# A change to a kernel

A Trainium2 kernel in Tile. Each change is traced through the code before it is run; then its result is given, and at the end why.

## The inputs

From the reference program:

~~~python
D_MODEL = 1024
BATCH = 1
SEQ = 1024
DEPTH = 1
GRID_W = 64
CTX_LEN = 256
EPS = 1e-6
CONV_W = 4
N_BRANCH = 3
S5_WIDTH = D_MODEL // 2
S5_GROUP = 16
S5_GROUPS = S5_WIDTH // S5_GROUP
S5_STATE = 64
M2_HEAD_DIM = 64
M2_INNER = D_MODEL
M2_HEADS = M2_INNER // M2_HEAD_DIM
M2_GROUPS = 4
M2_HPG = M2_HEADS // M2_GROUPS
M2_STATE = 64
M2_CHUNK = 128
M2_CONV_DIM = M2_INNER + 2 * M2_GROUPS * M2_STATE
LRU_WIDTH = D_MODEL // 2
LRU_BLOCKS = 8
LRU_BLOCK = LRU_WIDTH // LRU_BLOCKS
LRU_C = 8.0
N_EXPERTS = 16
CAPACITY = 2
D_EXPERT = D_MODEL
D_IN = S5_WIDTH + M2_INNER + M2_CONV_DIM + 2 * M2_HEADS + 2 * LRU_WIDTH + N_BRANCH * D_MODEL
kernel_name = 'hybrid_s5_ssd_rglru_ecmoe_diffusion'
~~~

The reference program's inputs, by name, type and shape:

~~~text
x: float32 [1, 1024, 1024]
c: float32 [1, 1024]
ctx: float32 [1, 256, 1024]
c_ctx: float32 [1024]
w_mod: float32 [1, 1024, 6144]
b_mod: float32 [1, 6144]
norm1_g: float32 [1, 1024]
norm2_g: float32 [1, 1024]
w_in: float32 [1, 1024, 7200]
s5_lam_re: float32 [1, 2, 32, 64]
s5_lam_im: float32 [1, 2, 32, 64]
s5_log_step: float32 [1, 2, 32]
s5_b_re: float32 [1, 2, 32, 64, 16]
s5_b_im: float32 [1, 2, 32, 64, 16]
s5_c_re: float32 [1, 2, 32, 16, 64]
s5_c_im: float32 [1, 2, 32, 16, 64]
s5_d: float32 [1, 512]
s5_w_glu: float32 [1, 512, 2048]
m2_conv_w: float32 [1, 4, 1536]
m2_conv_b: float32 [1, 1536]
m2_dt_bias: float32 [1, 2, 16]
m2_a_log: float32 [1, 2, 16]
m2_d: float32 [1, 16]
m2_norm_g: float32 [1, 1024]
m2_w_out: float32 [1, 1024, 1024]
lru_conv_w: float32 [1, 4, 512]
lru_conv_b: float32 [1, 512]
lru_w_a: float32 [1, 2, 8, 64, 64]
lru_b_a: float32 [1, 2, 512]
lru_w_x: float32 [1, 2, 8, 64, 64]
lru_b_x: float32 [1, 2, 512]
lru_lam: float32 [1, 2, 512]
lru_w_out: float32 [1, 512, 1024]
w_o: float32 [1, 1024, 1024]
moe_w_router: float32 [1, 1024, 16]
moe_w1: float32 [1, 16, 1024, 1024]
moe_w3: float32 [1, 16, 1024, 1024]
moe_w2: float32 [1, 16, 1024, 1024]
final_norm_g: float32 [1024]
~~~

## The kernel

This version passes the check below. Parts that the changes do not touch are left out, as marked.

~~~python
import math
from contextlib import ExitStack
import concourse.bass as bass
import concourse.tile as tile
from concourse import mybir
from concourse._compat import with_exitstack
F32 = mybir.dt.float32
F32R = mybir.dt.float32r
U32 = mybir.dt.uint32
I32 = mybir.dt.int32
AF = mybir.ActivationFunctionType
ALU = mybir.AluOpType
AX = mybir.AxisListType
PSUM = bass.MemoryType.PSUM
DRAM = bass.MemoryType.DRAM
P = 128
D = 1024
KC = 8
S = 1024
SC = 256
ST = S + SC
# ... lines 22 to 31 left out
OFF_U, OFF_Z, OFF_XBC, OFF_DT, OFF_XL, OFF_GL, OFF_G = 0, 512, 1536, 3072, 3104, 3616, 4128
def dap(t, off, dims):
    return bass.AP(tensor=t.tensor, offset=t.offset + off, ap=[list(d) for d in dims])
@with_exitstack
def backbone(ctx: ExitStack, tc: tile.TileContext, I, out, dbg=None, stop=None):
    nc = tc.nc
    V, A, G, T, Y = nc.vector, nc.scalar, nc.gpsimd, nc.tensor, nc.sync
    def emit(name, t, dt=F32):
        if dbg is None:
            return
        shape = tuple(t.shape)
        o = nc.dram_tensor("dbg_" + name, shape, dt, kind="ExternalOutput").ap()
        Y.dma_start(o, t)
        dbg.append("dbg_" + name)
    cp = ctx.enter_context(tc.tile_pool(name="const", bufs=1))
    dr = ctx.enter_context(tc.tile_pool(name="dram", bufs=1, space=DRAM))
# ... lines 48 to 52 left out
    def bank(name):
        return bankh[0](name)
    def pbank(name):
        return psp.tile([P, 512], F32, tag="pp", name=name, bufs=3)
    ident = cp.tile([P, P], F32, name="ident")
    jp = cp.tile([P, P], F32, name="jp")
    G.iota(jp, pattern=[[1, P]], base=0, channel_multiplier=-1, allow_small_or_imprecise_dtypes=True)
    V.tensor_scalar(ident, jp, 0.0, None, op0=ALU.is_equal)
    mle = cp.tile([P, P], F32, name="mle")
    V.tensor_scalar(mle, jp, 0.0, None, op0=ALU.is_ge)
    mge = cp.tile([P, P], F32, name="mge")
    V.tensor_scalar(mge, jp, 0.0, None, op0=ALU.is_le)
# ... lines 65 to 77 left out
    ccols = cp.tile([P, 64], F32, name="ccols")
    with tc.tile_pool(name="pq", bufs=1, reuse_waits="tile") as pq:
# ... lines 80 to 83 left out
        for nm, src, n in (("b_mod", I["b_mod"], 48), ("n1g", I["norm1_g"], 8), ("m2g", I["m2_norm_g"], 8),
                           ("m2cb", I["m2_conv_b"], 12), ("lcb", I["lru_conv_b"], 4),                            ("lba", I["lru_b_a"], 8), ("lbx", I["lru_b_x"], 8), ("llam", I["lru_lam"], 8)):
            Y.dma_start(prow[at:at + n, :], dap(src, 0, [[P, n], [1, P]]))
# ... lines 87 to 89 left out
        Y.dma_start(crow[0:48, :], dap(I["m2_conv_w"], 0, [[P, 48], [1, P]]))
        Y.dma_start(crow[48:64, :], dap(I["lru_conv_w"], 0, [[P, 16], [1, P]]))
        pb = bank("pb_par")
        T.transpose(pb[:, 0:P], prow, ident)
        T.transpose(pb[:, P:P + 64], crow, ident[:64, :64])
        V.tensor_copy(pcols, pb[:, 0:P])
        V.tensor_copy(ccols, pb[:, P:P + 64])
    def pc(nm, k):
        return pcols[:, PC[nm] + k:PC[nm] + k + 1]
    with tc.tile_pool(name="p0", bufs=1, reuse_waits="tile") as p0:
        craw = p0.tile([P, KC, 2], F32, name="craw")
        Y.dma_start(craw[:, :, 0], dap(I["c"], 0, [[KC, P], [1, KC]]))
        Y.dma_start(craw[:, :, 1], dap(I["c_ctx"], 0, [[KC, P], [1, KC]]))
        scc = cp.tile([P, KC, 2], F32, name="scc")
        A.activation(scc, craw, AF.Silu)
        ss = p0.tile([P, 10], F32, name="ss")
# ... lines 106 to 112 stand in the diff
            jk = p0.tile([P, D], mybir.dt.bfloat16, tag="jk", name=f"jk{i}", bufs=1)
            A.activation(jk, xt, AF.Square, accum_out=ss[:, i:i + 1])
            v = p0.tile([P, 4], F32, tag="v", name=f"v{i}", bufs=3)
            V.tensor_scalar(v[:, 0:1], ss[:, i:i + 1], 1.0 / D, EPS, op0=ALU.mult, op1=ALU.add)
            A.activation(v[:, 1:2], v[:, 0:1], AF.Sqrt)
# ... lines 118 to 120 left out
            V.tensor_scalar(v[:, 3:4], v[:, 3:4], -0.5, 1.5, op0=ALU.mult, op1=ALU.add)
            V.tensor_mul(v[:, 2:3], v[:, 2:3], v[:, 3:4])
            V.tensor_scalar(xt, xt, v[:, 2:3], None, op0=ALU.mult)
            for h in range(2):
                tb = bank(f"xtb{i}_{h}")
                for q in range(4):
                    T.transpose(tb[:, q * P:(q + 1) * P], xt[:, (4 * h + q) * P:(4 * h + q + 1) * P], ident)
                for q in range(4):
                    k = 4 * h + q
                    dst = xhT[k][:, i * P:(i + 1) * P]
                    if q % 2 == 0:
                        A.copy(dst, tb[:, q * P:(q + 1) * P])
# ... lines 133 to 164 left out
    def load_w(src, ld, col, m, nk, nm):
        with tc.high_priority(offset=WPRI):
            raw = wp.tile([P, nk, m], F32, tag="raw", name="raw_" + nm, bufs=3)
            Y.dma_start(raw, dap(src, col, [[ld, P], [P * ld, nk], [1, m]]))
# ... lines 169 to 173 left out
    def mm3(ps, wh, wl, xh, xl, nk, first=True, last=True):
        for k in range(nk):
            T.matmul(ps, wh(k), xh(k), start=(first and k == 0), stop=False)
            T.matmul(ps, wh(k), xl(k), start=False, stop=False)
            T.matmul(ps, wl(k), xh(k), start=False, stop=(last and k == nk - 1))
    def proj(col, m, joint, nm, evac):
        hi, lo = load_w(I["w_in"], 7200, col, m, KC, nm)
        chunks = [(0, 512, hxh, hxl, 0), (512, 512, hxh, hxl, 512)]
        if joint:
            chunks.append((1024, 256, hch, hcl, 0))
        for (t0, n, xh, xl, s0) in chunks:
            ps = pbank(f"pj_{nm}_{t0}")
            mm3(ps[:m, :n], lambda k: hi[:, k, :], lambda k: lo[:, k, :], lambda k: xh[:, k, s0:s0 + n], lambda k: xl[:, k, s0:s0 + n], KC)
# ... lines 187 to 199 stand in the diff
        NT = 19
        lam = p1.tile([P, 2, 32], F32, name="lam")
        pl = bank("pl")
        for e, nm in enumerate(("s5_lam_re", "s5_lam_im")):
            ln = p1.tile([32, 2, 64], F32, tag="ln", name=f"ln{e}", bufs=2)
            Y.dma_start(ln, dap(I[nm], 0, [[64, 32], [2048, 2], [1, 64]]))
            T.transpose(pl[:, e * 32:(e + 1) * 32], ln.rearrange("g d p -> g (d p)"), ident[:32, :32])
        V.tensor_copy(lam, pl[:, 0:64].rearrange("p (e g) -> p e g", e=2))
        step = p1.tile([P, 32], F32, name="step")
        for d in range(2):
            Y.dma_start(step[64 * d:64 * d + 64, :], dap(I["s5_log_step"], 32 * d, [[0, 64], [1, 32]]))
        A.activation(step, step, AF.Exp)
        arai = p1.tile([P, 2, 32], F32, name="arai")
        V.tensor_mul(arai, lam, step[:, None, :].to_broadcast([P, 2, 32]))
        a8 = p1.tile([P, 2, 32], F32, name="a8")
        V.tensor_scalar(a8, arai, 8.0, None, op0=ALU.mult)
        nA = p1.tile([P, NT], F32, name="nA")
        io = lambda t, st, n, b: G.iota(t, pattern=[[st, n]], base=b, channel_multiplier=0, allow_small_or_imprecise_dtypes=True)
# ... lines 218 to 225 stand in the diff
        io(nJ[0:64, 0:32], -1, 32, 31)
        io(nJ[64:128, 0:32], 1, 32, 0)
        io(nJ[0:64, 32:160], 1, 128, 0)
        io(nJ[64:128, 32:160], -1, 128, 127)
        pidx = p1.tile([64, 4], F32, name="pidx")
        G.iota(pidx[:, 0:1], pattern=[[1, 1]], base=0, channel_multiplier=1, allow_small_or_imprecise_dtypes=True)
        par = p1.tile([64, 2], F32, name="par")
        for q, b in enumerate((16.0, 32.0, 48.0)):
# ... lines 234 to 236 left out
        V.tensor_scalar(par[:, 0:1], par[:, 1:2], -1.0, 1.0, op0=ALU.mult, op1=ALU.add)
        eye16 = p1.tile([64, 16], F32, name="eye16")
        V.reduce_sum(eye16, ident[0:64, 0:64].rearrange("p (g o) -> p o g", o=16), axis=AX.X)
        d16 = p1.tile([64, 8], F32, name="d16")
        Y.dma_start(d16, dap(I["s5_d"], 0, [[1, 64], [64, 8]]))
        def sincos(ang, tmp, co, si):
            V.tensor_scalar(tmp, ang, INV_2PI, MAGIC, op0=ALU.mult, op1=ALU.add)
            V.tensor_scalar(tmp, tmp, MAGIC, None, op0=ALU.subtract)
            V.scalar_tensor_tensor(ang, tmp, -RC1, ang, op0=ALU.mult, op1=ALU.add)
            V.scalar_tensor_tensor(ang, tmp, -RC2, ang, op0=ALU.mult, op1=ALU.add)
            V.tensor_scalar(ang, ang, -math.pi, math.pi, op0=ALU.max, op1=ALU.min)
            A.activation(si, ang, AF.Sin)
            A.activation(tmp, ang, AF.Sin, scale=0.5)
            A.activation(tmp, tmp, AF.Square)
            V.tensor_scalar(co, tmp, -2.0, 1.0, op0=ALU.mult, op1=ALU.add)
        pw = p1.tile([P, 2, 32, NT], F32, name="pw")
# ... lines 253 to 259 stand in the diff
            nb = nA[:, None, :].to_broadcast(shp)
            V.tensor_mul(ang, arai[:, 1, :, None].to_broadcast(shp), nb)
            V.tensor_mul(mag, arai[:, 0, :, None].to_broadcast(shp), nb)
            A.activation(mag, mag, AF.Exp)
            sincos(ang, tmp, pw[:, 0], pw[:, 1])
            V.tensor_mul(pw[:, 0], pw[:, 0], mag)
            V.tensor_mul(pw[:, 1], pw[:, 1], mag)
            den = q4("den", 256).rearrange("p (a g) -> p a g", a=8)
# ... lines 268 to 283 left out
            Bn = [q4(f"Bn{e}", 512).rearrange("p (g i) -> p g i", i=16) for e in range(2)]
            for e, nm in enumerate(("s5_b_re", "s5_b_im")):
                for d in range(2):
                    Y.dma_start(Bn[e][64 * d:64 * d + 64], dap(I[nm], 32768 * d, [[16, 64], [1024, 32], [1, 16]]))
# ... lines 288 to 298 left out
            for e, nm in enumerate(("s5_c_re", "s5_c_im")):
                cb_ = bank(f"cb{e}")
                for b in range(4):
                    ct_ = p1.tile([P, 2, 64], F32, tag="ln", name=f"cld{e}{b}", bufs=2)
                    Y.dma_start(ct_, dap(I[nm], b * P * 64, [[64, P], [32768, 2], [1, 64]]))
# ... lines 304 to 311 stand in the diff
                if t0 < S:
                    h = t0 // 512
                    A.copy(u[:, :, 32 + h:160:2], ps.rearrange("p (t w) -> p t w", w=64))
# ... lines 315 to 321 stand in the diff
            ctile, half = divmod(hb, 2)
            g0 = 4 * hb
            gsl = slice(g0, g0 + 4)
            t5 = lambda nm, n=640: p1.tile([P, n], F32, tag="tt", name=f"{nm}{hb}", bufs=4)
            sh3 = [P, 4, 160]
            ang = t5("ra").rearrange("p (g c) -> p g c", g=4)
            tmp = t5("rt").rearrange("p (g c) -> p g c", g=4)
            co = p1.tile(sh3, F32, tag="co", name=f"co{hb}", bufs=S5B["co"])
            si = p1.tile(sh3, F32, tag="si", name=f"si{hb}", bufs=S5B["si"])
            V.tensor_mul(ang, a8[:, 1, gsl, None].to_broadcast(sh3), nJ[:, None, :].to_broadcast(sh3))
            sincos(ang, tmp, co, si)
            mc = p1.tile([P, 4, 32], F32, tag="mc", name=f"mc{hb}", bufs=1)
            V.tensor_mul(mc, a8[:, 0, gsl, None].to_broadcast([P, 4, 32]), nJ[:, None, 0:32].to_broadcast([P, 4, 32]))
            A.activation(mc, mc, AF.Exp)
            V.tensor_mul(co[:, :, 0:32], co[:, :, 0:32], mc)
            V.tensor_mul(si[:, :, 0:32], si[:, :, 0:32], mc)
            rho = p1.tile([P, 4, P], F32, tag="rho", name=f"rho{hb}", bufs=S5B["rho"])
            r8 = p1.tile([P, 4], F32, tag="r8", name=f"r8{hb}", bufs=2)
            A.activation(r8, a8[:, 0, gsl], AF.Exp)
# ... lines 341 to 375 left out
            G.tensor_mul(vg(tg), c_i, gr)
            G.tensor_add(Gt[:, 1], Gt[:, 1], tg)
            kf = bank(f"kf{hb}")
            kb = bank(f"kb{hb}")
            for jj in range(2):
                for e in range(2):
                    g = 2 * jj + e
                    lh = lambda h, q: cB[h, 2 * q, g0 + 2 * jj:g0 + 2 * jj + 2, :].rearrange("p g i -> p (g i)")
                    r = slice(32 * jj, 32 * jj + 32)
                    for q in range(2):
                        T.matmul(kf[r, e * 128:e * 128 + 128], lh(slice(0, 64), q), Gt[0:64, q, g, 0:128], start=(q == 0), stop=(q == 1))
                        T.matmul(kb[r, e * 144:e * 144 + 144], lh(slice(64, 128), q), Gt[64:128, q, g, :], start=(q == 0), stop=(q == 1))
            rsb = p1.tile([64, 240], F32, tag="rsb", name=f"rsb{hb}", bufs=2)
            for e in range(2):
                for o, src in ((slice(0, 112), kb[0:64, e * 144 + 32:e * 144 + 144]), (slice(112, 240), kf[0:64, e * 128:e * 128 + 128]),
                               (slice(112, 128), kb[0:64, e * 144:e * 144 + 16])):
                    if e == 0 and o.stop != 128:
                        V.tensor_scalar(rsb[:, o], src, par[:, 0:1], None, op0=ALU.mult)
                    else:
                        V.scalar_tensor_tensor(rsb[:, o], src, par[:, e:e + 1], rsb[:, o], op0=ALU.mult, op1=ALU.add)
# ... lines 396 to 413 stand in the diff
                    T.matmul(cx[:, e, g, :], Pm[:, e, g, :], U[:, g * 160:g * 160 + 32], start=True, stop=True)
            fin = p1.tile([P, 2, 4], F32, tag="fin", name=f"fin{hb}", bufs=2)
            ta = p1.tile([P, 2, 4, 32], F32, tag="ta", name=f"ta{hb}", bufs=1)
            wr, wi = co[:, :, 0:32], si[:, :, 0:32]
# ... lines 418 to 426 left out
            for e in range(2):
                vp = bank(f"vp{hb}_{e}").rearrange("p (g c) -> p g c", g=4)
                for g in range(4):
                    T.matmul(vp[0:64, g, :], Pm[:, e, g, 0:64], U[:, g * 160 + 31:g * 160 + 159], start=True, stop=True)
                    T.matmul(vp[64:128, g, :], Pm[:, e, g, 64:128], U[:, g * 160 + 33:g * 160 + 161], start=True, stop=True)
# ... lines 432 to 443 left out
            for e in range(2):
# ... lines 445 to 447 left out
                V.tensor_tensor_scan(w[0:64, :], rf[0:64, :], w[0:64, :], 0.0, op0=ALU.mult, op1=ALU.add)
                V.tensor_tensor_scan(w[64:128, ::-1], rf[64:128, ::-1], w[64:128, ::-1], 0.0, op0=ALU.mult, op1=ALU.add)
            E2 = [t5("ea"), t5("eb")]
# ... lines 451 to 454 left out
            V.tensor_mul(v3(tw), v3(W[1]), cx_)
            V.scalar_tensor_tensor(E2[1][:, 0:512], E2[1][:, 0:512], -1.0, tw[:, 0:512], op0=ALU.mult, op1=ALU.subtract)
            yp = bank(f"yp{hb}").rearrange("p (g c) -> p g c", g=4)
            for g in range(4):
# ... lines 459 to 476 stand in the diff
            def ev(ps, t0, n):
                o = 2 + t0 if t0 < S else 1029
                A.copy(xp[:, o:o + n], ps[:, :n])
            proj(col, P, True, nm, ev)
            ac = p1.tile([P, 1283], F32, tag="ac", name="ac_" + nm, bufs=3)
            A.activation(ac, xp[:, 0:1283], AF.Identity, bias=bias, scale=wcol(0))
            for k in range(1, 4):
# ... lines 484 to 511 stand in the diff
                A.activation(dtT[:, t0:t0 + n], ps[:32, :n], AF.Identity, bias=dtb)
            proj(OFF_DT, 32, True, "dt", dt_ev)
            pd = bank("pd")
            for c in range(10):
                T.transpose(pd[:, c * 32:c * 32 + 32], dtT[:, c * P:(c + 1) * P], ident[:32, :32])
# ... lines 517 to 520 left out
        for ctile in range(4):
            u_proj(ctile)
        dt_task()
        for hb in range(8):
            if hb < 7:
                s5_tab(hb + 1)
            s5_dat(hb)
            n = 3 if hb < 4 else 2
            for _ in range(n):
# ... lines 530 to 533 left out
    if dbg is not None:
        emit("s5", s5_dram)
    cstack.close()
    def softplus(x, n, pool, nm):
        t = [pool.tile([P, n], F32, tag=f"sp{q}", name=f"sp{q}_{nm}", bufs=1) for q in range(3)]
        A.activation(t[0], x, AF.Abs)
        A.activation(t[0], t[0], AF.Exp, scale=-1.0)
        V.tensor_scalar(t[1], t[0], 2.0, None, op0=ALU.add)
# ... lines 542 to 545 left out
        for q in (13, 11, 9, 7, 5, 3):
            V.scalar_tensor_tensor(t[2], t[2], 1.0 / q, t[1], op0=ALU.add, op1=ALU.mult)
        V.scalar_tensor_tensor(t[2], t[2], 1.0, t[0], op0=ALU.add, op1=ALU.mult)
        V.tensor_scalar(t[1], x, 0.0, None, op0=ALU.max)
# ... lines 550 to 557 stand in the diff
        softplus(dt, 320, p2, "d")
        dtv = dt.rearrange("p (c d h) -> p c d h", c=10, d=2)
        arow = p2.tile([P, 32], F32, name="arow")
        Y.dma_start(arow, dap(I["m2_a_log"], 0, [[0, P], [1, 32]]))
        A.activation(arow, arow, AF.Exp)
        la = p2.tile(n3, F32, name="la")
        V.scalar_tensor_tensor(la.rearrange("p c d h -> p c (d h)"), dt.rearrange("p (c e) -> p c e", c=10), -1.0,
                               arow[:, None, :].to_broadcast([P, 10, 32]), op0=ALU.mult, op1=ALU.mult)
        lf = la.rearrange("p c d h -> p (c d h)")
        pA = bank("pA")
# ... lines 568 to 604 stand in the diff
        ssum = p2.tile([P, S], F32, name="ssum")
        cf = lambda k: (8, 9)[k] if k < 2 else k - 2
        cb = lambda k: (9, 8)[k] if k < 2 else 9 - k
        def states():
            Sp = None
            v16 = lambda t: t.rearrange("p (h e) -> p h e", h=16)
            for k in range(9):
# ... lines 612 to 618 stand in the diff
                        T.matmul(st[g // 2][64 * d:64 * d + 64, (g % 2) * 256:(g % 2 + 1) * 256],
                                 xk[:, D + 64 * g:D + 64 * g + 64], xd[:, 256 * g:256 * g + 256], start=True, stop=True)
                Sn = p2.tile([P, D], F32, tag="Sn", name=f"Sn{k}", bufs=2)
                if k > 0:
                    V.tensor_mul(v16(Sn), v16(Sp), decS[:, k, :, None].to_broadcast([P, 16, 64]))
                for q in range(2):
                    sl = slice(q * 512, (q + 1) * 512)
                    if k == 0:
                        V.tensor_copy(Sn[:, sl], st[q])
# ... lines 628 to 660 stand in the diff
            V.tensor_mul(CB[:, 0], pcb[:, 0:P], mle)
            V.tensor_mul(CB[:, 1], pcb[:, 0:P], mge)
            for d in range(2):
                for h in range(4):
                    V.tensor_scalar(rowb[:, d, h], rowb[:, d, h], XA[:, c, d, 4 * g + h:4 * g + h + 1], 0.0, op0=ALU.subtract, op1=ALU.min)
            A.activation(rowb, rowb, AF.Exp)
            for d in range(2):
                for h in range(4):
                    V.scalar_tensor_tensor(rowb[:, d, h], rowb[:, d, h], dtv[:, c, d, 4 * g + h:4 * g + h + 1], CB[:, d], op0=ALU.mult, op1=ALU.mult)
            G.tensor_mul(dec, dec, Cd[:, None, :].to_broadcast([P, 4, P]))
            if c % 4 == 0:
                for t in range(2):
                    yps[t] = bank(f"yps{g}{c}{t}")
            for t in range(2):
# ... lines 675 to 701 stand in the diff
                for q in range(2):
                    wm = p2.tile([P, 1024], F32, tag="wm2", name=f"wm{half}{j}{q}", bufs=2)
                    Y.dma_start(wm, dap(I["w_mod"], j * 6 * D + 2 * D + half * 2 * D + q * D, [[KC * 6 * D, P], [1, 1024]]))
                    for n in range(2):
                        r = 32 * (2 * q + n)
                        T.matmul(pm[r:r + 1, :], scc[:, j, 0:1], wm[:, n * 512:(n + 1) * 512], start=(j == 0), stop=(j == KC - 1))
            for n in range(4):
                mr = p2.tile([P, 512], F32, tag="mr", name=f"mr{half}{n}", bufs=1)
                r = slice(32 * n, 32 * n + 1)
                Y.dma_start(mr[r], dap(I["b_mod"], 2 * D + half * 2 * D + n * 512, [[1, 1], [1, 512]]))
                V.tensor_add(mr[r], mr[r], pm[r, :])
                Y.dma_start(dap(modd, half * 2 * D + n * 512, [[1, 1], [1, 512]]), mr[r])
# ... lines 714 to 724 left out
        rbc = p2.tile([P, S], F32, tag="xd", name="rbc", bufs=2)
        for h in range(2):
            pr_ = bank(f"rb{h}")
            T.matmul(pr_, ones, ssum[:, h * 512:(h + 1) * 512], start=True, stop=True)
            sl = rbc[:, h * 512:(h + 1) * 512]
            V.tensor_scalar(sl, pr_, 1.0 / D, EPS, op0=ALU.mult, op1=ALU.add)
        A.activation(rbc, rbc, AF.Sqrt)
# ... lines 732 to 738 stand in the diff
    mgd = [dr.tile([KC, P, S], F32, name=f"mgd{i}") for i in range(2)]
    mstack = ExitStack()
    def load_y(pool, src, n, scale=None):
        hi, lo = [], []
        for k in range(n):
            raw = pool.tile([P, S], F32, tag="mg", name="yraw", bufs=2)
            Y.dma_start(raw, src[k])
            if scale is not None:
                V.tensor_scalar(raw, raw, scale(k), None, op0=ALU.mult)
# ... lines 748 to 751 left out
            hi.append(a)
            lo.append(b)
        return hi, lo
    def sigm(pool, ps, nm):
# ... lines 756 to 764 stand in the diff
            if prev is not None:
                Y.dma_start(mg, prev[d])
            for h in range(2):
                sl = slice(h * 512, (h + 1) * 512)
                po = []
                for q, (wh, wl) in enumerate(ws):
                    ps = bank(f"bo{nm}{d}{h}{q}")
                    mm3(ps, lambda k: wh[:, k, :], lambda k: wl[:, k, :], lambda k: hi[k][:, sl], lambda k: lo[k][:, sl], n)
                    po.append(ps)
                pg = pbank(f"bg{nm}{d}{h}")
                mm3(pg, lambda k: gw[0][:, k, :], lambda k: gw[1][:, k, :], lambda k: hxh[:, k, sl], lambda k: hxl[:, k, sl], KC)
                with tc.high_priority(offset=WPRI):
                    sg = sigm(pool, pg, "sgg")
                    if len(po) == 2:
                        s2 = sigm(pool, po[1], "sgl")
                        V.tensor_mul(s2, s2, po[0])
                        V.tensor_mul(mg[:, sl], s2, sg)
                    else:
                        if rbc is not None:
                            G.tensor_mul(sg, sg, rbc[:, sl])
                        V.tensor_mul(sg, sg, po[0])
                        V.tensor_add(mg[:, sl], mg[:, sl], sg)
            done(d, mg)
    with tc.tile_pool(name="p3a", bufs=1, reuse_waits="tile") as p3a:
        lsp = p3a.tile([P, 8], F32, name="lsp")
        V.tensor_scalar(lsp, pcols[:, PC["llam"]:PC["llam"] + 8], -1.0, None, op0=ALU.mult)
        softplus(lsp, 8, p3a, "l")
        lsc = p3a.tile([P, 2, 8], F32, name="lsc")
        V.tensor_scalar(lsc[:, 0], lsp, -8.0, None, op0=ALU.mult)
# ... lines 794 to 800 stand in the diff
            G.memset(lw, 0.0)
            for e, nm in enumerate(("lru_w_a", "lru_w_x")):
                for hh in range(2):
                    Y.dma_start(lw[64 * hh:64 * hh + 64, e, :, 64 * hh:64 * hh + 64],
                                dap(I[nm], (2 * t + hh) * 4096, [[64, 64], [8 * 4096, 2], [1, 64]]))
# ... lines 806 to 813 stand in the diff
                a, q = lt("la"), lt("lq")
                A.activation(a, r, AF.Exp, scale=lsc[:, 0, 4 * d + t:4 * d + t + 1])
                A.activation(r, r, AF.Tanh, scale=lsc[:, 1, 4 * d + t:4 * d + t + 1])
                V.tensor_mul(q, a, a)
                V.scalar_tensor_tensor(q, q, 1.0, r, op0=ALU.add, op1=ALU.mult)
                A.activation(q, q, AF.Sqrt)
# ... lines 820 to 845 stand in the diff
        a = mp.tile([P, S], F32R, name=f"mhi{d}")
        b = mp.tile([P, S], F32R, name=f"mlo{d}")
        A.copy(a, mg)
        V.tensor_sub(b, mg, a.bitcast(F32))
        ms.append((a, b))
        if dbg is not None:
            emit(f"merged{d}", mg)
    with tc.tile_pool(name="p3c", bufs=1, reuse_waits="tile") as p3c:
        branch(p3c, lru_dram, 4, I["lru_w_out"], D, 2, "l", mgd[1], mdone)
    hstack.close()
    wstack.close()
    accd = dr.tile([S, D], F32, name="accd")
    h2d = dr.tile([S, D], F32, name="h2d")
    rp = ctx.enter_context(tc.tile_pool(name="rp", bufs=1, reuse_waits="tile"))
    affT = rp.tile([16, S], F32, name="affT")
    def rstd_of(ssq, v):
        V.tensor_scalar(v[:, 0:1], ssq, 1.0 / D, EPS, op0=ALU.mult, op1=ALU.add)
# ... lines 863 to 869 left out
    with tc.tile_pool(name="p4", bufs=1, reuse_waits="tile") as p4:
# ... lines 871 to 881 left out
        bc = {}
        for nm, r in (("m2", 0), ("m3", 1), ("m4", 2)):
            t = p4.tile([P, D], F32, name="bc_" + nm)
# ... lines 885 to 891 left out
        for i in range(8):
# ... lines 893 to 901 left out
                    V.tensor_mul(xr[:, sl], ps, bc["m2"][:, sl])
# ... lines 903 to 927 left out
            lt = bank(f"lt{i}")
# ... lines 929 to 952 left out
    with tc.tile_pool(name="p5", bufs=1, reuse_waits="tile") as p5:
# ... lines 954 to 1000 left out
        def stage_b(e, hid):
            X = tsplit(hid, f"h{e}")
            py = [psp5.tile([P, 512], F32, tag="py", name=f"py_{e}{n}", bufs=2) for n in range(2)]
            mm_e(py, X, I["moe_w2"], e, "w2")
            ys = p5.tile([P, D], F32, tag="ysm", name=f"ysm{e}", bufs=2)
# ... lines 1006 to 1013 left out
        prev = None
        for e in range(16):
# ... lines 1016 to 1018 left out
            prev = (e, hid)
# ... lines 1020 to 1031 left out
def build(inputs, dbg=None, stop=None):
# ... lines 1033 to 1035 left out
    arrays, I = {}, {}
    for name in _INS:
        a = np.ascontiguousarray(inputs[name])
        arrays[f"in_{name}_dram"] = a
        I[name] = nc.dram_tensor(f"in_{name}_dram", a.shape, mybir.dt.from_np(a.dtype), kind="ExternalInput").ap()
    out = nc.dram_tensor("out_0_dram", (1, S, D), F32, kind="ExternalOutput").ap()
    with tile.TileContext(nc) as tc:
        backbone(tc, I, out, dbg=dbg, stop=stop)
# ... lines 1044 to 1049 left out
~~~

## The check

Each version is built for the chip and then run in the instruction-level simulator with its race detector on. The run must end, and the outputs must be finite and agree with the reference within bounds. A version can fail by a data race, a semaphore race, a deadlock, NaN or inf, wrong values, a read of memory that it has not written, or a refusal by the build. The simulator fills memory that was never written with NaN and refuses most reads of bytes that still belong to an earlier tile. Tile gives a tile its slot at its first write; tiles of one tag take their slots in the order in which the code first writes them, while other ready work may be reordered; a deadlock over slots is found when the kernel is built.

## Change 1, to the kernel above

~~~diff
--- before.py
+++ after.py
@@ -106,7 +106,7 @@
         xhT = [p0.tile([P, ST], F32, name=f"xhT{k}") for k in range(KC)]
         xts = []
         for i in range(10):
-            xt = p0.tile([P, D], F32, tag="xt", name=f"xt{i}", bufs=6)
+            xt = p0.tile([P, D], F32, tag="xt", name=f"xt{i}", bufs=5)
             src = I["x"] if i < 8 else I["ctx"]
             Y.dma_start(xt, dap(src, (i % 8) * P * D, [[D, P], [1, D]]))
             xts.append(xt)
@@ -187,13 +187,14 @@
             with tc.high_priority(offset=WPRI):
                 evac(ps, t0, n)
     s5_dram = dr.tile([4, P, S], F32, name="s5_dram")
-    xcd = [dr.tile([P, ST], F32, name=f"xcd{t}") for t in range(4)]
+    xcd = [dr.tile([P, 1283], F32, name=f"xcd{t}") for t in range(4)]
     gld = [dr.tile([P, S], F32, name=f"gld{t}") for t in range(4)]
-    xbcd = [dr.tile([P, ST], F32, name=f"xbcd{t}") for t in range(12)]
+    xbcd = [dr.tile([P, 2, S], F32, name=f"xbcd{t}") for t in range(4)]
+    bcd = [dr.tile([P, 2, S], F32, name=f"bcd{t}") for t in range(4)]
     dt = cp.tile([P, 320], F32, name="dt")
-    xtd = dr.tile([10, P, 1280], F32, name="xtd")
-    entd = dr.tile([8, P, D], F32, name="entd")
-    szd = dr.tile([8, P, S], F32, name="szd")
+    xed = dr.tile([10, P, 4, 512], F32, name="xed")
+    btd = dr.tile([10, P, 256], F32, name="btd")
+    szd = [dr.tile([P, 2, S], F32, name=f"szd{t}") for t in range(4)]
     dtb = cp.tile([32, 1], F32, name="dtb")
     Y.dma_start(dtb, dap(I["m2_dt_bias"], 0, [[1, 32], [1, 1]]))
     with tc.tile_pool(name="p1", bufs=1, reuse_waits="tile") as p1:
@@ -218,8 +219,8 @@
         io(nA[0:64, 0:9], 1, 9, 0)
         io(nA[64:128, 0:1], 1, 1, 0)
         io(nA[64:128, 1:9], -1, 8, 8)
-        io(nA[0:64, 9:17], -1, 8, 7)
-        io(nA[64:128, 9:17], 1, 8, 0)
+        io(nA[0:64, 9:17], 1, 8, 0)
+        io(nA[64:128, 9:17], -1, 8, 7)
         io(nA[:, 17:18], 1, 1, 1)
         io(nA[:, 18:19], 1, 1, 8)
         nJ = p1.tile([P, 160], F32, name="nJ")
@@ -253,7 +254,7 @@
         if True:
             shp = [P, 32, NT]
             q5 = lambda nm, n: p1.tile([P, 640], F32, tag="tt", name=nm, bufs=4)[:, 0:n]
-            q4 = lambda nm, n: p1.tile([P, 512], F32, tag="td", name=nm, bufs=6)[:, 0:n]
+            q4 = lambda nm, n: p1.tile([P, 512], F32, tag="td", name=nm, bufs=5)[:, 0:n]
             ang = q5("ang", 32 * NT).rearrange("p (g b) -> p g b", b=NT)
             mag = q5("mag", 32 * NT).rearrange("p (g b) -> p g b", b=NT)
             tmp = q5("tmp", 32 * NT).rearrange("p (g b) -> p g b", b=NT)
@@ -304,8 +305,8 @@
                     T.transpose(cb_[:, b * P:(b + 1) * P], ct_.rearrange("r d p -> r (d p)"), ident)
                 V.tensor_copy(Cn[:, e], cb_)
         Cv = Cn.rearrange("p e (g o) -> p e g o", o=16)
-        ud = [dr.tile([P, 8, 160], F32, name=f"ud{c}") for c in range(4)]
-        yd = [dr.tile([P, 8, P], F32, name=f"yd{c}") for c in range(4)]
+        ud = [dr.tile([P, 640], F32, name=f"ud{c}") for c in range(8)]
+        yd = [dr.tile([P, 4, P], F32, name=f"yd{c}") for c in range(8)]
         def u_proj(ctile):
             u = p1.tile([P, 8, 160], F32, tag="ac", name=f"ush{ctile}", bufs=3)
             def ev(ps, t0, n):
@@ -315,7 +316,8 @@
                 else:
                     A.copy(u[:, :, 0:32], ps[:, :n].rearrange("p (c t) -> p t c", t=8))
             proj(OFF_U + ctile * P, P, True, f"u{ctile}", ev)
-            Y.dma_start(ud[ctile], u)
+            for g in range(8):
+                Y.dma_start(dap(ud[2 * ctile + g // 4], (g % 4) * 160 + 7 * 16 * 640, [[640, 16], [-16 * 640, 8], [1, 160]]), u[16 * g:16 * g + 16])
         rd = [dr.tile([64, 240], F32, name=f"rd{h}") for h in range(8)]
         st5 = {}
         def s5_tab(hb):
@@ -396,18 +398,16 @@
             V.scalar_tensor_tensor(rsb[:, 112:128], eye16, d16[:, hb:hb + 1], rsb[:, 112:128], op0=ALU.mult, op1=ALU.add)
             Y.dma_start(rd[hb], rsb)
             M = p1.tile([P, 4, P], F32, tag="M", name=f"M{hb}", bufs=S5B["M"])
-            for s in range(8):
-                Y.dma_start(M[16 * s:16 * s + 16], dap(rd[hb], (7 - s) * 16, [[240, 16], [16 * 240, 4], [1, P]]))
+            for g in range(4):
+                Y.dma_start(M[:, g, :], dap(rd[hb], g * 3840, [[16, 8], [240, 16], [1, P]]))
             st5[hb] = (co, si, rho, Pm, Gt, M)
         def s5_dat(hb):
             ctile, half = divmod(hb, 2)
-            t5 = lambda nm, n=512: p1.tile([P, n], F32, tag="td", name=f"{nm}{hb}", bufs=6)
+            t5 = lambda nm, n=512: p1.tile([P, n], F32, tag="td", name=f"{nm}{hb}", bufs=5)
             co, si, rho, Pm, Gt, M = st5.pop(hb)
             U = p1.tile([P, 641], F32, tag="U", name=f"U{hb}", bufs=2)
             G.memset(U[:, 640:641], 0.0)
-            for s in range(8):
-                Y.dma_start(U[16 * s:16 * s + 16, 0:640].rearrange("i (g c) -> i g c", g=4),
-                            dap(ud[ctile], (half * 64 * 8 + s) * 160, [[1280, 16], [16 * 1280, 4], [1, 160]]))
+            Y.dma_start(U[:, 0:640], ud[hb])
             cx = bank(f"cx{hb}").rearrange("p (e g c) -> p e g c", e=4, g=4)
             for e in range(2):
                 for g in range(4):
@@ -459,18 +459,18 @@
                 T.matmul(yp[:, g, :], M[:, g, :], U[:, g * 160 + 32:g * 160 + 160], start=True, stop=False)
                 T.matmul(yp[:, g, :], Gt[:, 0, g, 16:144], v3(E2[0])[:, g, :], start=False, stop=False)
                 T.matmul(yp[:, g, :], Gt[:, 1, g, 16:144], v3(E2[1])[:, g, :], start=False, stop=True)
-            ys = p1.tile([P, 4, P], F32, tag="td", name=f"ys{hb}", bufs=6)
+            ys = p1.tile([P, 4, P], F32, tag="td", name=f"ys{hb}", bufs=5)
             A.copy(ys, yp)
-            for s in range(8):
-                Y.dma_start(dap(yd[ctile], (half * 64 * 8 + s) * P, [[8 * P, 16], [16 * 8 * P, 4], [1, P]]), ys[16 * s:16 * s + 16])
+            Y.dma_start(yd[hb], ys)
             if half == 1:
                 yl = p1.tile([P, 8, P], F32, tag="ac", name=f"yl{ctile}", bufs=3)
-                Y.dma_start(yl, yd[ctile])
+                for g in range(8):
+                    Y.dma_start(yl[16 * g:16 * g + 16], dap(yd[2 * ctile + g // 4], (g % 4) * P, [[512, 16], [16 * 512, 8], [1, P]]))
                 yn = p1.tile([P, S], F32, tag="ac", name=f"yn{ctile}", bufs=3)
                 A.activation(yn.rearrange("p (h t w) -> p t w h", h=2, t=8), yl.rearrange("p t (w h) -> p t w h", h=2), AF.Gelu_apprx_tanh)
                 Y.dma_start(s5_dram[ctile], yn)
         def conv_proj(col, wcol, bias, nm, func, dst, tok=None):
-            xp = p1.tile([P, 1286], F32, tag="xp", name="xp_" + nm, bufs=1)
+            xp = p1.tile([P, 1286], F32, tag="xp", name="xp_" + nm, bufs=2)
             G.memset(xp[:, 0:2], 0.0)
             G.memset(xp[:, 1026:1029], 0.0)
             G.memset(xp[:, 1285:1286], 0.0)
@@ -484,28 +484,41 @@
                 V.scalar_tensor_tensor(ac, xp[:, k:k + 1283], wcol(k), ac, op0=ALU.mult, op1=ALU.add)
             if func is not None:
                 A.activation(ac, ac, func)
-            Y.dma_start(dst[:, 0:S], ac[:, 0:S])
-            Y.dma_start(dst[:, S:ST], ac[:, 1027:1283])
             if tok is None:
+                dst(ac)
+                return
+            dst(ac)
+            if tok >= 10:
                 return
             for (c0, n) in ((8, 2), (0, 4), (4, 4)):
                 tb = bank(f"xtb_{nm}{c0}")
                 for q in range(n):
                     o = (c0 + q) * P if c0 < 8 else 1027 + q * P
                     T.transpose(tb[:, q * P:(q + 1) * P], ac[:, o:o + P], ident)
-                ts_ = p1.tile([P, 512], F32, tag="td", name=f"ts_{nm}{c0}", bufs=6)
+                ts_ = p1.tile([P, 512], F32, tag="td", name=f"ts_{nm}{c0}", bufs=5)
                 A.copy(ts_[:, 0:n * P], tb[:, 0:n * P])
-                Y.dma_start(dap(xtd, c0 * P * 1280 + tok, [[1280, P], [P * 1280, n], [1, P]]), ts_[:, 0:n * P].rearrange("p (c e) -> p c e", c=n))
+                if tok < 8:
+                    o = dap(xed, c0 * P * 2048 + (tok // 2) * 512 + (tok % 2) * P, [[2048, P], [P * 2048, n], [1, P]])
+                else:
+                    o = dap(btd, c0 * P * 256 + (tok - 8) * P, [[256, P], [P * 256, n], [1, P]])
+                Y.dma_start(o, ts_[:, 0:n * P].rearrange("p (c e) -> p c e", c=n))
         def xl_task(t):
-            conv_proj(OFF_XL + t * P, lambda k: ccols[:, 48 + 4 * k + t:49 + 4 * k + t], pc("lcb", t), f"xl{t}", None, xcd[t])
+            conv_proj(OFF_XL + t * P, lambda k: ccols[:, 48 + 4 * k + t:49 + 4 * k + t], pc("lcb", t), f"xl{t}", None, lambda ac: Y.dma_start(xcd[t], ac))
         def gl_task(t):
             def ev(ps, t0, n):
-                gt = p1.tile([P, 512], F32, tag="td", name=f"gt{t}_{t0}", bufs=6)
+                gt = p1.tile([P, 512], F32, tag="td", name=f"gt{t}_{t0}", bufs=5)
                 A.activation(gt, ps, AF.Gelu_apprx_tanh)
                 Y.dma_start(gld[t][:, t0:t0 + n], gt)
             proj(OFF_GL + t * P, P, False, f"gl{t}", ev)
+        def xb_store(t, ac):
+            if t < 8:
+                Y.dma_start(xbcd[t // 2][:, t % 2, :], ac[:, 0:S])
+                return
+            for gg in range(2):
+                for cpy in range(2):
+                    Y.dma_start(bcd[2 * (t % 2) + gg][64 * cpy:64 * cpy + 64, (t - 8) // 2, :], ac[64 * gg:64 * gg + 64, 0:S])
         def xb_task(t):
-            conv_proj(OFF_XBC + t * P, lambda k: ccols[:, 12 * k + t:12 * k + t + 1], pc("m2cb", t), f"xb{t}", AF.Silu, xbcd[t], None if t >= 10 else t * P)
+            conv_proj(OFF_XBC + t * P, lambda k: ccols[:, 12 * k + t:12 * k + t + 1], pc("m2cb", t), f"xb{t}", AF.Silu, lambda ac: xb_store(t, ac), t)
         def dt_task():
             dtT = p1.tile([32, ST], F32, tag="ac", name="dtT", bufs=3)
             def dt_ev(ps, t0, n):
@@ -550,8 +563,8 @@
         V.scalar_tensor_tensor(x, t[2], 2.0, t[1], op0=ALU.mult, op1=ALU.add)
     lru_dram = dr.tile([4, P, S], F32, name="lru_dram")
     modd = dr.tile([4, D], F32, name="modd")
-    m2_dram = dr.tile([8, P, S], F32, name="m2_dram")
-    rowsd = dr.tile([2, 32, S], F32, name="rowsd")
+    m2_dram = [dr.tile([P, 2, S], F32, name=f"m2_dram{g}") for g in range(4)]
+    rowsd = dr.tile([4, 2, 4, S], F32, name="rowsd")
     rbd = dr.tile([1, S], F32, name="rbd")
     with tc.tile_pool(name="p2", bufs=1, reuse_waits="tile") as p2:
         n3 = [P, 10, 2, 16]
@@ -568,37 +581,31 @@
         T.matmul(pA[:, 0:320], mle, lf, start=True, stop=True)
         pT = bank("pT")
         T.matmul(pT[:, 0:320], ones, lf, start=True, stop=True)
+        pB = bank("pB")
+        T.matmul(pB[:, 0:320], mge, lf, start=True, stop=True)
         XA = p2.tile(n3, F32, name="XA")
-        pAv = pA[:, 0:320].rearrange("p (c d h) -> p c d h", c=10, d=2)
-        V.tensor_copy(XA[:, :, 0], pAv[:, :, 0])
-        V.tensor_sub(XA[:, :, 1], la[:, :, 1], pAv[:, :, 1])
+        for d, pp_ in ((0, pA), (1, pB)):
+            V.tensor_copy(XA[:, :, d], pp_[:, 0:320].rearrange("p (c d h) -> p c d h", c=10, d=2)[:, :, d])
         At = p2.tile(n3, F32, name="At")
         V.tensor_copy(At.rearrange("p c d h -> p (c d h)"), pT[:, 0:320])
         dtd = p2.tile(n3, F32, name="dtd")
-        V.tensor_sub(dtd[:, :, 0], At[:, :, 0], XA[:, :, 0])
-        V.tensor_scalar(dtd[:, :, 1], XA[:, :, 1], -1.0, None, op0=ALU.mult)
+        V.tensor_sub(dtd, At, XA)
         V.tensor_scalar(dtd, dtd, 0.0, None, op0=ALU.min)
         A.activation(dtd, dtd, AF.Exp)
         V.tensor_mul(dtd, dtd, dtv)
-        dout = p2.tile([P, 8, 2, 16], F32, name="dout")
-        V.tensor_copy(dout[:, :, 0], XA[:, 0:8, 0])
-        V.tensor_add(dout[:, :, 1], At[:, 0:8, 1], XA[:, 0:8, 1])
-        V.tensor_scalar(dout, dout, 0.0, None, op0=ALU.min)
-        A.activation(dout, dout, AF.Exp)
         decS = p2.tile([P, 10, 16], F32, name="decS")
         A.activation(decS[0:64, 0:2], At[0:64, 8:10, 0], AF.Exp)
         A.activation(decS[0:64, 2:10], At[0:64, 0:8, 0], AF.Exp)
         A.activation(decS[64:128, 0:2], At[64:128, 8:10, 1][:, ::-1], AF.Exp)
         A.activation(decS[64:128, 2:10], At[64:128, 0:8, 1][:, ::-1], AF.Exp)
-        for e, src in enumerate((XA, dout)):
-            rw = p2.tile([32, S], F32, tag="Sn", name=f"rw{e}", bufs=2)
-            for h in range(2):
-                pr_ = bank(f"prw{e}{h}")
-                for q in range(4):
-                    c = 4 * h + q
-                    T.transpose(pr_[0:32, q * P:(q + 1) * P], src[:, c].rearrange("p d h -> p (d h)"), ident)
-                V.tensor_copy(rw[:, h * 512:(h + 1) * 512], pr_[0:32, :])
-            Y.dma_start(rowsd[e], rw)
+        rw = p2.tile([32, S], F32, tag="Sn", name="rw", bufs=2)
+        for h in range(2):
+            pr_ = bank(f"prw{h}")
+            for q in range(4):
+                T.transpose(pr_[0:32, q * P:(q + 1) * P], XA[:, 4 * h + q].rearrange("p d h -> p (d h)"), ident)
+            V.tensor_copy(rw[:, h * 512:(h + 1) * 512], pr_[0:32, :])
+        for d in range(2):
+            Y.dma_start(dap(rowsd, d * 4 * S, [[8 * S, 4], [S, 4], [1, S]]), rw[16 * d:16 * d + 16])
         Dc = p2.tile([P, 8], F32, name="Dc")
         for hh in range(2):
             Y.dma_start(Dc[64 * hh:64 * hh + 64, :], dap(I["m2_d"], hh, [[0, 64], [2, 8]]))
@@ -612,7 +619,8 @@
                 st = [bank(f"st{k}_{q}") for q in range(2)]
                 for d, c in ((0, cf(k)), (1, cb(k))):
                     xk = p2.tile([P, 1280], F32, tag="xk", name=f"xk{k}{d}", bufs=3)
-                    Y.dma_start(xk, xtd[c])
+                    Y.dma_start(xk[:, 0:D].rearrange("p (g e) -> p g e", g=4), xed[c][:, :, 0:256])
+                    Y.dma_start(xk[:, D:D + 256], btd[c])
                     xd = p2.tile([P, D], F32, tag="xd", name=f"xd{k}{d}", bufs=2)
                     G.tensor_mul(v16(xd), v16(xk[:, 0:D]), dtd[:, c, d, :, None].to_broadcast([P, 16, 64]))
                     for g in range(4):
@@ -628,33 +636,28 @@
                     else:
                         V.tensor_add(Sn[:, sl], Sn[:, sl], st[q])
                 if k > 0:
-                    Y.dma_start(entd[cf(k + 1)][0:64], Sn[0:64])
-                    Y.dma_start(entd[cb(k + 1)][64:128], Sn[64:128])
+                    Y.dma_start(xed[cf(k + 1)][0:64, :, 256:512], Sn[0:64].rearrange("p (g e) -> p g e", g=4))
+                    Y.dma_start(xed[cb(k + 1)][64:128, :, 256:512], Sn[64:128].rearrange("p (g e) -> p g e", g=4))
                 Sp = Sn
         def z_task(t):
             def ev(ps, t0, n):
                 zt = p2.tile([P, 512], F32, tag="zt", name=f"zt{t}{t0}", bufs=2)
                 A.activation(zt, ps, AF.Silu)
-                Y.dma_start(szd[t][:, t0:t0 + n], zt)
+                Y.dma_start(szd[t // 2][:, t % 2, t0:t0 + n], zt)
             proj(OFF_Z + t * P, P, False, f"z{t}", ev)
         yps = {}
         def chunk(g, c):
             q0 = c * P
-            r0 = 64 * (g % 2)
-            xt = p2.tile([P, 256], F32, tag="xt", name=f"xt{g}{c}", bufs=3)
-            Y.dma_start(xt, xtd[c][:, 256 * g:256 * g + 256])
-            Ent = p2.tile([P, 256], F32, tag="Ent", name=f"Ent{g}{c}", bufs=3)
-            Y.dma_start(Ent, entd[c][:, 256 * g:256 * g + 256])
-            Bc = p2.tile([64, P], F32, tag="Bc", name=f"Bc{g}{c}", bufs=3)
-            Y.dma_start(Bc, xbcd[8 + g // 2][r0:r0 + 64, q0:q0 + P])
-            Cd = p2.tile([P, P], F32, tag="Cd", name=f"Cd{g}{c}", bufs=3)
+            xe = p2.tile([P, 512], F32, tag="xe", name=f"xe{g}{c}", bufs=3)
+            Y.dma_start(xe, xed[c][:, g, :])
+            bc_ = p2.tile([P, 2, P], F32, tag="bc", name=f"bc{g}{c}", bufs=3)
+            Y.dma_start(bc_, bcd[g][:, :, q0:q0 + P])
+            Bc, Cd = bc_[0:64, 0, :], bc_[:, 1, :]
             rowb = p2.tile([P, 2, 4, P], F32, tag="rowb", name=f"rowb{g}{c}", bufs=3)
+            Y.dma_start(rowb.rearrange("p d h q -> p (d h) q"), dap(rowsd, g * 8 * S + q0, [[0, P], [S, 8], [1, P]]))
             dec = p2.tile([P, 4, P], F32, tag="dec", name=f"dec{g}{c}", bufs=2)
             for d in range(2):
-                Y.dma_start(Cd[64 * d:64 * d + 64, :], xbcd[10 + g // 2][r0:r0 + 64, q0:q0 + P])
-                o = (d * 16 + 4 * g) * S + q0
-                Y.dma_start(rowb[:, d], dap(rowsd[0], o, [[0, P], [S, 4], [1, P]]))
-                Y.dma_start(dec[64 * d:64 * d + 64], dap(rowsd[1], o, [[0, 64], [S, 4], [1, P]]))
+                A.activation(dec[64 * d:64 * d + 64], rowb[64 * d:64 * d + 64, d], AF.Exp)
             pcb = bank(f"pcb{g}{c}")
             T.matmul(pcb[:, 0:P], Bc, Cd[0:64, :], start=True, stop=True)
             CB = p2.tile([P, 2, P], F32, tag="CB", name=f"CB{g}{c}", bufs=2)
@@ -675,27 +678,26 @@
                 for hh in range(2):
                     h = 2 * t + hh
                     o_ = yps[t][64 * hh:64 * hh + 64, (c % 4) * P:(c % 4 + 1) * P]
-                    xh_ = xt[:, h * 64:(h + 1) * 64]
+                    xh_ = xe[:, h * 64:(h + 1) * 64]
                     T.matmul(o_, xh_, rowb[:, 0, h], start=True, stop=False)
                     T.matmul(o_, xh_, rowb[:, 1, h], start=False, stop=False)
-                    T.matmul(o_, Ent[:, h * 64:(h + 1) * 64], dec[:, h], start=False, stop=True)
+                    T.matmul(o_, xe[:, 256 + h * 64:256 + (h + 1) * 64], dec[:, h], start=False, stop=True)
             if c % 4 == 3:
+                cs = slice((c // 4) * 512, (c // 4 + 1) * 512)
+                xq = p2.tile([P, 2, 512], F32, tag="xq", name=f"xq{g}{c}", bufs=1)
+                Y.dma_start(xq, xbcd[g][:, :, cs])
+                zq = p2.tile([P, 2, 512], F32, tag="zq", name=f"zq{g}{c}", bufs=1)
+                Y.dma_start(zq, szd[g][:, :, cs])
                 for t in range(2):
-                    cs = slice((c // 4) * 512, (c // 4 + 1) * 512)
                     tt = 2 * g + t
-                    xq = p2.tile([P, 512], F32, tag="xq", name=f"xq{g}{c}{t}", bufs=2)
-                    Y.dma_start(xq, xbcd[tt][:, cs])
-                    zq = p2.tile([P, 512], F32, tag="zq", name=f"zq{g}{c}{t}", bufs=2)
-                    Y.dma_start(zq, szd[tt][:, cs])
-                    V.scalar_tensor_tensor(xq, xq, Dc[:, tt:tt + 1], yps[t], op0=ALU.mult, op1=ALU.add)
-                    V.tensor_mul(xq, xq, zq)
-                    Y.dma_start(m2_dram[tt][:, cs], xq)
+                    V.scalar_tensor_tensor(xq[:, t], xq[:, t], Dc[:, tt:tt + 1], yps[t], op0=ALU.mult, op1=ALU.add)
+                    V.tensor_mul(xq[:, t], xq[:, t], zq[:, t])
                     if tt == 0:
-                        A.activation(ssum[:, cs], xq, AF.Square)
+                        A.activation(ssum[:, cs], xq[:, t], AF.Square)
                     else:
-                        sq = p2.tile([P, 512], F32, tag="zq", name=f"sq{g}{c}{t}", bufs=2)
-                        A.activation(sq, xq, AF.Square)
-                        G.tensor_add(ssum[:, cs], ssum[:, cs], sq)
+                        A.activation(zq[:, t], xq[:, t], AF.Square)
+                        G.tensor_add(ssum[:, cs], ssum[:, cs], zq[:, t])
+                Y.dma_start(m2_dram[g][:, :, cs], xq)
         def mod_task(half):
             pm = bank(f"pm2_{half}")
             for j in range(KC):
@@ -732,7 +734,7 @@
         V.reciprocal(rbc, rbc)
         Y.dma_start(rbd, rbc[0:1, :])
     if dbg is not None:
-        emit("m2", m2_dram); emit("rbc", rbd)
+        [emit(f"m2{g}", m2_dram[g]) for g in range(4)]; emit("rbc", rbd)
     if stop == "p2":
         hstack.close()
         return
@@ -756,9 +758,11 @@
         t = pool.tile([P, 512], F32, tag="sg", name=nm, bufs=3)
         A.activation(t, ps, AF.Sigmoid)
         return t
-    def branch(pool, src, n, w, wcols, gate, nm, prev, done, scale=None, rbc=None):
+    def branch(pool, src, n, w, wcols, gate, nm, prev, done, scale=None, rbc=None, hook=None):
         hi, lo = load_y(pool, src, n, scale)
         for d in range(KC):
+            if hook is not None:
+                hook(d)
             ws = [load_w(w, wcols, c0 + d * P, P, n, f"{nm}{d}_{c0}") for c0 in range(0, wcols, D)]
             gw = load_w(I["w_in"], 7200, OFF_G + gate * D + d * P, P, KC, f"{nm}g{d}")
             mg = pool.tile([P, S], F32, tag="mg", name=f"mg{nm}{d}", bufs=2)
@@ -794,7 +798,7 @@
         V.tensor_scalar(lsc[:, 1], lsp, 8.0, None, op0=ALU.mult)
         SQE = math.sqrt(EPS)
         def lru_tile(t):
-            lt = lambda nm, b=1: p3a.tile([P, ST], F32, tag=nm, name=f"{nm}{t}", bufs=b)
+            lt = lambda nm, b=1: p3a.tile([P, 1283], F32, tag=nm, name=f"{nm}{t}", bufs=b)
             xc = lt("lxc")
             Y.dma_start(xc, xcd[t])
             lw = p3a.tile([P, 2, 2, P], F32, tag="lw", name=f"lw{t}", bufs=1)
@@ -806,8 +810,10 @@
             hs = None
             for d in range(2):
                 r, ig = lt("lr"), lt("li")
+                G.memset(r[:, 1024:1027], 0.0)
+                G.memset(ig[:, 1024:1027], 0.0)
                 for e, (dst, bn) in enumerate(((r, "lba"), (ig, "lbx"))):
-                    for (t0, n) in ((0, 512), (512, 512), (1024, 256)):
+                    for (t0, n) in ((0, 512), (512, 512), (1027, 256)):
                         ps = bank(f"lps{t}{d}{e}{t0}")
                         T.matmul(ps[:, :n], lw[:, e, d, :], xc[:, t0:t0 + n], start=True, stop=True)
                         A.activation(dst[:, t0:t0 + n], ps[:, :n], AF.Sigmoid, bias=pc(bn, 4 * d + t))
@@ -820,26 +826,25 @@
                 V.tensor_mul(ig, ig, xc)
                 V.scalar_tensor_tensor(ig, q, SQE, ig, op0=ALU.max, op1=ALU.mult)
                 if d == 0:
-                    V.tensor_tensor_scan(q[:, S:ST], a[:, S:ST], ig[:, S:ST], 0.0, op0=ALU.mult, op1=ALU.add)
+                    V.tensor_tensor_scan(q[:, 1027:1283], a[:, 1027:1283], ig[:, 1027:1283], 0.0, op0=ALU.mult, op1=ALU.add)
                     hs = p3a.tile([P, S], F32, tag="lh", name=f"lh{t}", bufs=1)
-                    V.tensor_tensor_scan(hs, a[:, 0:S], ig[:, 0:S], q[:, ST - 1:ST], op0=ALU.mult, op1=ALU.add)
+                    V.tensor_tensor_scan(hs, a[:, 0:S], ig[:, 0:S], q[:, 1282:1283], op0=ALU.mult, op1=ALU.add)
                 else:
-                    V.tensor_tensor_scan(q[:, S:ST][:, ::-1], a[:, S:ST][:, ::-1], ig[:, S:ST][:, ::-1], 0.0, op0=ALU.mult, op1=ALU.add)
-                    V.tensor_tensor_scan(q[:, 0:S][:, ::-1], a[:, 0:S][:, ::-1], ig[:, 0:S][:, ::-1], q[:, S:S + 1], op0=ALU.mult, op1=ALU.add)
+                    V.tensor_tensor_scan(q[:, 1027:1283][:, ::-1], a[:, 1027:1283][:, ::-1], ig[:, 1027:1283][:, ::-1], 0.0, op0=ALU.mult, op1=ALU.add)
+                    V.tensor_tensor_scan(q[:, 0:S][:, ::-1], a[:, 0:S][:, ::-1], ig[:, 0:S][:, ::-1], q[:, 1027:1028], op0=ALU.mult, op1=ALU.add)
                     V.tensor_add(hs, hs, q[:, 0:S])
                     gl = a[:, 0:S]
                     Y.dma_start(gl, gld[t])
                     V.tensor_mul(hs, hs, gl)
                     Y.dma_start(lru_dram[t], hs)
-        branch(p3a, s5_dram, 4, I["s5_w_glu"], 2 * D, 0, "s", None, lambda d, mg: Y.dma_start(mgd[0][d], mg))
-        for t in range(4):
-            lru_tile(t)
+        branch(p3a, s5_dram, 4, I["s5_w_glu"], 2 * D, 0, "s", None, lambda d, mg: Y.dma_start(mgd[0][d], mg),
+               hook=lambda d: lru_tile(d // 2) if d % 2 == 0 else None)
     if dbg is not None:
         emit("lru", lru_dram)
     with tc.tile_pool(name="p3b", bufs=1, reuse_waits="tile") as p3b:
         rbc = p3b.tile([P, S], F32, name="rbc3")
         Y.dma_start(rbc, dap(rbd, 0, [[0, P], [1, S]]))
-        branch(p3b, m2_dram, 8, I["m2_w_out"], D, 1, "m", mgd[0], lambda d, mg: Y.dma_start(mgd[1][d], mg), scale=lambda k: pc("m2g", k), rbc=rbc)
+        branch(p3b, [m2_dram[k // 2][:, k % 2, :] for k in range(8)], 8, I["m2_w_out"], D, 1, "m", mgd[0], lambda d, mg: Y.dma_start(mgd[1][d], mg), scale=lambda k: pc("m2g", k), rbc=rbc)
     mp = tc.alloc_tile_pool(name="mp", bufs=1, reuse_waits="tile", side="right")
     ms = []
     def mdone(d, mg):
~~~

### Trace

1. Inventory, in diff order.
- p0: tag `xt` bufs 6→5.
- DRAM: `xcd` widened to 1283; `xbcd` becomes 4×[P,2,S]; new `bcd`, `xed`, `btd`; `szd` is paired.
- `nA` cols 9:17: exponents swapped between the partition halves.
- Tag `td` 6→5; `xp` 1→2.
- `ud`/`yd` go per hb, `ud` written with a negative step; `M` loaded per g; `U` in one DMA; `ys`/`yl` reshaped.
- `conv_proj`: `dst` is a callable, `tok` a tile number.
- p2: `pB` bank added, `XA[:,:,1]` and `dtd` redefined, `dout` removed, `rowsd` is [4,2,4,S]; `xe`, `bc` replace four tags; `dec` comes from `rowb`; `xq`/`zq` hold both t.
- p3: `hook` interleaves `lru_tile`; width 1283 with two memsets.

2. `xt` at 5. `jk`, at the same indentation as the append, continues the loop, so each tile is consumed in its own trip. With 10 tiles over 6 slots `xts` could not have kept them alive. Trip 5 takes slot 0 after xt0's transposes.

3. S5 input order. `u[16g:16g+16]` is [16,8,160]; the destination starts at (g%4)*160 + 71680 with dims 640×16, -10240×8, 1×160. Time t lands in row 16*(7-t)+i. g=0: t=0 fills rows 112..127, t=7 rows 0..15. g=7 goes to ud[2c+1], column 480. Lowest address is 0; highest is 71680+9600+480+159=81919, the last element of 128*640. Four g's fill each `ud` entirely, so `U[:, 0:640]` reads only written bytes.

4. Does M follow the reversal? Old: M row 16s+i read (7-s)*16+240i+3840g. New: row 16s'+i reads 16s'+240i+3840g. With s'=7-s these agree. Largest address: 3*3840+112+3600+127=15359, the last of 64*240.

5. Do the state-input powers follow? Old forward exponent at s was 7-s, hence s' now: `io(nA[0:64, 9:17], 1, 8, 0)`. Backward was s, hence 7-s': `-1, 8, 7`. Both match. The lines building `Pm` are left out; columns 0:9, 17 and 18 are unchanged.

6. Output. M's columns keep their order, so ys row 16s+o is time s. `yl[16g+o, s]` reads (g%4)*128+512o+8192s of yd[2c+g//4]. Last: 384+7680+57344+127=65535, in bounds. The read is issued at half==1, after both yd writes in code, and Tile orders DRAM tile accesses.

7. Shape question: `M[:, g, :]` is [128,128] while its source is [8,16,128]; `rw[16*d:16*d+16]` is [16,1024] against [4,4,1024]. Counts match (16384 each) and flat order is the intended one. The split is on the DRAM side, where the Trainium skill's DMA page places such blocking; the SBUF side keeps partitions in dim 0. Whether the builder demands equal ranks is not shown; this remains a residual risk, as does the negative DRAM step of step 3.

8. conv stores. `xp` is written at 0:2, 2:1026, 1026:1029, 1029:1285 and 1285, so all 1283 columns of `ac` are finite. xb t=0 writes xbcd[0][:,0]; t=7 xbcd[3][:,1]. t=8: bcd[0], bcd[1] slot 0, both copies; t=9: bcd[2], bcd[3]; t=10, 11: slot 1. Old B for group g was rows 64*(g%2) of tile 8+g//2: identical. tok=5: xed column 2*512+128, group 2 second half. tok=9: btd column 128. tok 10 and 11 return early.

9. `td` at 5. In `s5_dat` the printed closing stage holds W0, W1, ea, eb and `tw`: five; `ys` comes after W and `tw` die. The setup's `q4` users are `den` and the two `Bn` tiles, three in all. p1 space: xp +5144, td -2048, net +3096 bytes before padding; the total cannot be formed.

10. p2 algebra. `mle` gives the inclusive prefix A. `mge[p,j]` is 1 for p≥j, giving suffix B=T-Aex. Old XA for d=1 was la-A=-Aex; the new one differs by T, which cancels in rowb minus XA inside one chunk. dtd: T-A for d=0, T-B=Aex for d=1, both as before. Old dout was A and T-Aex; `dec` is now exp(A) and exp(B). The dropped min 0 cannot matter materially, since la is negative by construction. `pA`, `pT`, `pB` are three 1280-byte outputs in separate banks, each V op taking one PSUM input.

11. rowsd: d, row 4g+h goes to g*8S+d*4S+h*S. Read: g*8S+q0, [S,8], giving d then h. Match. `dec` reads `rowb[64d:64d+64, d]` before the in-place subtract; that write after read is tracked by Tile.

12. xed. Columns 0:256 of each group come from tok 0..7. States k=1 writes cf(2)=0 top and cb(2)=7 bottom; k=4 writes chunk 3 top and 4 bottom; k=8 writes 7 top and 0 bottom. Every chunk 0..7 gets both halves before `xe` reads 512 columns. Chunks 8, 9 are read only through 0:256. New p2 tags: xe 6144 + bc 3072 = 9216, replacing 3072+3072+1536+1536 = 9216. xq 4096 and zq 4096 are unchanged, and `dout` frees 1024.

13. Tail at c=3 and 7: `xq[:, t]` is multiplied by `zq[:, t]` before the square overwrites it. g=0,t=0 initialises ssum. z tiles 2g and 2g+1 were both needed at this same chunk before. p3b reads k as m2_dram[k//2][:, k%2], consistent.

14. LRU. The gap 1024:1027 of r, ig is memset to 0; then a=exp(0)=1, r=tanh(0)=0, q=(1+1)*0=0, sqrt 0. No NaN. Segments 0, 512 and 1027..1282 fill the rest. Forward carry `q[:, 1282:1283]`, backward carry `q[:, 1027:1028]`: the correct ends. Growth is 12 bytes per tile before padding.

15. Hook: d=0,2,4,6 run lru_tile 0..3, once each. Its private tags start with l; the shared banks are first written in code order and freed by sigmoids that depend only on lru tiles. No cycle appears. `lru_dram` is read later, in p3c.

16. Weighing: no certain fault found. The riskiest new access is the reversed `ud` write, closed by the matching `M` offsets and `nA` lines. Remaining doubts are a build refusal over unequal DMA shapes or space, and a slot deadlock in unseen `td` users. The forecast is a pass.

Verdict before the run: it passes the check (chance of passing: 77 in 100).

### Result

The version passed the check.

## Why change 1 passed

A near version read memory that it had not written, or went out of bounds:

~~~text
RuntimeError: Attempt to read data for sbuf tensor lr0_7157 (id: 787) accessed memory that's potentially conflicting with
  - wm170_6173 (line 705, id: 663)
~~~

From that version to this one:

~~~diff
--- before.py
+++ after.py
@@ -811,4 +811,6 @@
             for d in range(2):
                 r, ig = lt("lr"), lt("li")
+                G.memset(r[:, 1024:1027], 0.0)
+                G.memset(ig[:, 1024:1027], 0.0)
                 for e, (dst, bn) in enumerate(((r, "lba"), (ig, "lbx"))):
                     for (t0, n) in ((0, 512), (512, 512), (1027, 256)):
~~~

The easiest place to break is the three-column gap that the conv layout brings into `lru_tile`. The tiles grew to `[P, 1283]`, but the sigmoids fill only `(0, 512), (512, 512), (1027, 256)`, so columns 1024 to 1026 of `r` and `ig` have no matmul result. `A.activation(a, r, AF.Exp, ...)` still reads the whole tile. The lines `G.memset(r[:, 1024:1027], 0.0)` and `G.memset(ig[:, 1024:1027], 0.0)` fill exactly that hole on every trip, for both `d`.

The near version lacks only these lines. Its message names a read of `lr0_7157` over bytes of `wm170_6173`, a weight tile of the closed p2 pool; the reader is likely the Exp. The deciding rule is the check's refusal of bytes that still belong to an earlier tile.

With zeros the gap gives a = 1, tanh = 0, q = 0. `xc` is finite there because `ac` is computed and stored over all 1283 columns. The scans use 0:S and 1027:1283, so the gap never enters a result; for the same reason the near version's stale bytes would probably leave a chip's values intact (not run).

The reversed S5 row order also holds: the `ud` write, the `M` offsets and both `nA` halves change together.

The trace in hindsight. Step 14 decided it: it names the gap 1024:1027, the two memsets, and the three remaining segments.

Step 16 ranks the reversed `ud` write as riskiest, while the near run failed at the gap. Step 5 says that the lines building `Pm` are left out; the W and `tw` tiles in step 9, the separate banks in step 10 and the bank argument in step 15 also rest on unprinted definitions. The pass settles for the build the doubts over unequal DMA shapes, the negative DRAM step, space and a `td` deadlock.

To carry over. When a tile is widened to carry a padded layout, list the column ranges its producers write and compare them with the full width that later whole-tile instructions read; any gap whose read the check refuses needs its own write, or reads that skip it, even if no result uses it.
